# A change to a kernel

A Trainium2 kernel in raw Bass. Each change is traced through the code before it is run; then its result is given, and at the end why.

## The inputs

From the reference program:

~~~python
D_MODEL = 2048
BATCH = 1
SEQ = 256
DEPTH = 2
CHUNK = 64
N_A = max(1, DEPTH // 2)
N_B = DEPTH - N_A
EPS = 1e-6
PLE_DIM = 256
D_FF = 4 * D_MODEL
SSM_EXPAND = 2
D_INNER = SSM_EXPAND * D_MODEL
SSM_HEADDIM = 64
SSM_HEADS = D_INNER // SSM_HEADDIM
SSM_GROUPS = 8
SSM_STATE = 128
CONV_W = 4
GN = SSM_GROUPS * SSM_STATE
CONV_DIM = D_INNER + 2 * GN
IN_PROJ_DIM = D_INNER + CONV_DIM + SSM_HEADS
MLA_HEADS = 16
QK_NOPE = 128
QK_ROPE = 64
QK_HEAD = QK_NOPE + QK_ROPE
V_HEAD = 128
Q_LORA = 512
KV_LORA = 512
ROPE_THETA = 10000.0
Q_BLOCK = 128
kernel_name = 'yoco_mamba2_mla_hybrid'
~~~

The reference program's inputs, by name, type and shape:

~~~text
x: float32 [1, 256, 2048]
p: float32 [2, 1, 256, 256]
positions: int32 [1, 256]
ln_mix: float32 [2, 2048]
ln_mlp: float32 [2, 2048]
mlp_w1: float32 [2, 2048, 8192]
mlp_w2: float32 [2, 8192, 2048]
ple_norm: float32 [2, 2048]
ple_gate_w: float32 [2, 2048, 2048]
ple_proj_w: float32 [2, 256, 2048]
ssm_in_w: float32 [1, 2048, 10304]
ssm_conv_w: float32 [1, 4, 6144]
ssm_conv_b: float32 [1, 6144]
ssm_dt_bias: float32 [1, 64]
ssm_a_log: float32 [1, 64]
ssm_d: float32 [1, 64]
ssm_norm: float32 [1, 4096]
ssm_out_w: float32 [1, 4096, 2048]
kv_in_norm: float32 [2048]
w_dkv: float32 [2048, 512]
ckv_norm: float32 [512]
w_kr: float32 [2048, 64]
w_uk: float32 [512, 2048]
w_uv: float32 [512, 2048]
k_nope_norm: float32 [128]
k_rope_norm: float32 [64]
w_dq: float32 [1, 2048, 512]
cq_norm: float32 [1, 512]
w_uq: float32 [1, 512, 3072]
q_nope_norm: float32 [1, 128]
q_rope_norm: float32 [1, 64]
mla_out_w: float32 [1, 2048, 2048]
~~~

## The kernel

This version passes the check below. Parts that the changes do not touch are left out, as marked.

~~~python
import math
from contextlib import ExitStack
from itertools import chain
import numpy as np
import concourse.bass as bass
from concourse import mybir
F32, F32R, BF16, I32 = mybir.dt.float32, mybir.dt.float32r, mybir.dt.bfloat16, mybir.dt.int32
ALU, ACT, AX = mybir.AluOpType, mybir.ActivationFunctionType, mybir.AxisListType
P = 128
TOK, NT = 256, 2
D = 2048
KT = D // P
# ... lines 13 to 15 left out
D_INNER, HEADS, HDIM, GROUPS, STATE, CONV_W = 2 * D, 64, 64, 8, 128, 4
GW = D_INNER // GROUPS
GH = HEADS // GROUPS
GN = GROUPS * STATE
CONV_TILES = (D_INNER + 2 * GN) // P
COL_Z, COL_X, COL_B = 0, D_INNER, 2 * D_INNER
# ... lines 22 to 28 left out
NB = D // 512
# ... lines 30 to 42 left out
BLOCKS = (4, 4, 3, 3, 3, 3)
X_PAIR, Z_PAIR = "BBABAB", "AABABA"
# ... lines 45 to 49 left out
OUT_TAIL = [[(sum(BLOCKS) + 4 * m + n, "BA"[n % 2]) for n in range(NB)] for m in range(3)]
V_MIX, V_MLP, V_PLE, V_KVIN, V_CKV, V_CQ, V_KN, V_QN = 0, 32, 64, 96, 112, 116, 120, 121
V_CONV = 128
V_SSM = 384
V_ROWS = (V_QN + 1, P, (CONV_W + 1) * CONV_TILES - P, D_INNER // P)
DT, DA, NCS, WGT, SKIP = 0, 2, 4, 6, 8
class Walk:
# ... lines 57 to 60 left out
    def tick(self, name):
        k = self.k.get(name, 0)
        self.k[name] = k + 1
        return k
    def now(self, name, less=0):
        return self.at(name, self.k.get(name, 0) - less)
    def skip(self, name, n=1):
        self.k[name] = self.k.get(name, 0) + n
def trunk_kernel(nc, x, p, positions, ln_mix, ln_mlp, mlp_w1, mlp_w2, ple_norm, ple_gate_w, ple_proj_w,
# ... lines 70 to 73 left out
    with ctx:
        def sb(name, shape, dt=F32):
            return ctx.enter_context(nc.sbuf_tensor(name, shape, dt))
        def sem(name):
            return ctx.enter_context(nc.semaphore(name))
        NH = NT * QUAD
        h = sb("h", [P, NT, D])
        xa_both = sb("xa", [P, KT, 2, TOK], F32R)
        xa = xa_both[:, :, 0], xa_both[:, :, 1]
        ya = sb("ya_hi", [P, KT, TOK], F32R), sb("ya_lo", [P, KT, TOK], F32R)
        ya_bytes = 4 * KT * TOK
        over_ya = [nc.alloc_sbuf_tensor_at(f"rows{n}", [P, 5 * TOK], F32,
                                           offset=nc.sbuf_base - (2 - n) * ya_bytes + 4 * TOK * 11) for n in range(2)]
# ... lines 87 to 92 stand in the diff
        vt = sb("vt", [P, 4 * P])
        bc = sb("bc", [P, 5, 64])
        hq = sb("hq", [P, 10, HEADS])
        cos, sin = sb("cos", [P, NT, HALF]), sb("sin", [P, NT, HALF])
        ssq, rstd = sb("ssq", [P, 6, NT, NB]), sb("rstd", [P, 6, NT])
        power, rstd_sq = sb("power", [P, 7, 16]), sb("rstd_sq", [P, 2, NT])
        r_sb, sq_sb, tmp = sb("r_sb", [P, NT, 512]), sb("sq_sb", [P, NT, 512]), sb("tmp", [P, 4, TOK])
# ... lines 100 to 104 left out
        def part(*shape):
            n, a = math.prod(shape), at[0]
            at[0] += n
            assert at[0] <= SCRATCH, at
            v = scratch[:, a:a + n]
            if len(shape) == 2:
                return v.rearrange("p (a b) -> p a b", a=shape[0])
            if len(shape) == 3:
                return v.rearrange("p (a b c) -> p a b c", a=shape[0], b=shape[1])
            return v
        bct = part(2, GROUPS, TOK)
# ... lines 116 to 123 stand in the diff
        xw_parts = [half[:, 8:10].rearrange("p a t -> p (a t)") for half in ya]
# ... lines 125 to 131 stand in the diff
        carried = tmp[:, 2:4, :].rearrange("p a b -> p (a b)").rearrange("p (a b) -> p a b", a=GH)
        at[0] = 0
        vrows, pos_f, freq = part(4, P), part(NT), part(HALF)
        ang, turns = part(NT, HALF), part(NT, HALF)
        at[0] = late
        pad = [part(NT, HEADS) for _ in range(4)]
        at[0] = 0
        prj, p_sb = part(NT, D), part(NT, PLE)
        at[0] = 0
        qf, sqf = part(NT, QUAD * QH), part(NT, QUAD * QH)
        q8, sq8 = (v.rearrange("p t n -> p (t n)").rearrange("p (n d) -> p n d", d=QH) for v in (qf, sqf))
        ktm, vtm = part(NT, 512), [part(NT, 512), part(NT, 512)]
        k_t, q_t = (v[:, :, :].rearrange("p t n -> p (t n)").rearrange("p (a b) -> p a b", a=QUAD)
                    for v in (r_sb, sq_sb))
        qr_t, kr_t = xa[0][:, 8:12], xa_both[:, 12]
        qrp = part(NT * QUAD, P)
        prob = [part(3 * P), part(3 * P)]
        prob_t = part(3 * P)
        kr_tm = part(NT, ROPE)
        krp = vtm[1][:, 0, :].rearrange("p (s t d) -> p s t d", s=2, t=NT)
        krow_t = prob_t[0:ROPE, 0:TOK]
        ksq = sqf[:, :, 0:512]
        table = [part(NT, HALF) for _ in range(4)]
        acc_a, acc_b = [ctx.enter_context(nc.psum_tensor(f"acc_{n}", [P, 2, 512], F32)) for n in "ab"]
        bank = [acc_a[:, 0], acc_a[:, 1], acc_b[:, 0], acc_b[:, 1]]
        tp = ctx.enter_context(nc.psum_tensor("tp", [P, 4, TOK], F32))
        mid_both = ctx.enter_context(nc.psum_tensor("mid", [P, 2, 512], F32))
        mid = [mid_both[:, 0], mid_both[:, 1]]
        acc = {"A": bank[0:2], "B": bank[2:4], "M": mid}
# ... lines 161 to 163 left out
        halves = {"A": acc_a[:, :, :], "B": acc_b[:, :, :], "M": mid_both[:, :, :],
# ... lines 165 to 173 left out
        s_raw = [sem(f"loaded{n}") for n in range(RAW)]
        s_x0 = [sem(f"x_in0_{n}") for n in range(2)]
        s_x = [None] + [sem(f"x_in{n}") for n in range(1, NB)]
        S = {n: sem(n) for n in (
# ... lines 178 to 198 left out
            "Tv", "vt",
# ... lines 200 to 202 left out
            "dt_x", "dt_e",
            "dt_u", "dt_ln",
            "dt_a", "Tcs",
            "dt_w", "dt_exp",
            "xr",
# ... lines 208 to 215 stand in the diff
            "xd",
            "cst",
            "Tcst",
            "cs_out",
            "csb",
# ... lines 221 to 231 left out
            "Tyt",
# ... lines 233 to 250 left out
            "qrot",
            "Tq", "qt",
            "sc",
            "mx",
            "pe",
# ... lines 256 to 261 stand in the diff
        in_w, out_w = ssm_in_w[0], ssm_out_w[0]
        def c512(start):
            return slice(start, start + 512)
        def row_tiles(weight):
            return weight.rearrange("(r p) n -> p r n", p=P)
# ... lines 267 to 269 left out
        def _(sp):
            w = Walk(sp)
            def load(view, dst=lambda v: v):
                g = w.tick("G")
                if g >= RAW:
                    sp.wait_ge(S["lo"], w.at("G", g - RAW + 1))
                sp.dma_start(dst(raw[:, g % RAW]), view).then_inc(s_raw[g % RAW], 16)
            def unit(weight, cols, r0=0, jobs=None):
                v = row_tiles(weight)
                for k in range(KT // 2):
# ... lines 280 to 298 stand in the diff
                    cols = slice(GW * g, GW * g + GW)
                    for n in range(CONV_W):
                        sp.dma_start(tap_rows[n], ssm_conv_w[0][n, cols].partition_broadcast(P))\
                            .then_inc(S["taps"], 16)
                    for n in range(2):
                        cols = slice(GW * g + TOK * n, GW * g + TOK * n + TOK)
# ... lines 305 to 310 stand in the diff
            sp.dma_start(vrows[0:ln_mix.shape[0] * KT, 0], ln_mix.rearrange("l (a b) -> (l a) b", b=P))\
                .then_inc(S["mix"], 16)
            for k in range(KT // 2):
                first_chunk(k)
                if k in (2, 4):
                    blk = k // 2 + 1
                    sp.dma_start(h[:, :, c512(512 * blk)], x_in[:, :, c512(512 * blk)]).then_inc(s_x[blk], 16)
            for n, v in enumerate((ssm_dt_bias[0], ssm_a_log[0], ssm_d[0], q_rope_norm[0], k_rope_norm)):
                sp.dma_start(bc[:, n], v.partition_broadcast(P)).then_inc(S["loads"], 16)
            sp.dma_start(pos_i[:, :], positions[0].rearrange("(t p) -> p t", p=P),
                         allow_slow_non_contiguous=True).then_inc(S["loads"], 16)
# ... lines 322 to 343 stand in the diff
                for q in range(3):
                    for j in range(1, 4):
                        unit(up, c512(q * D + 512 * j))
                    for n in range(NB):
                        unit(down, c512(512 * n), q * KT)
                    unit(up, c512(q * D + D))
                for j in range(1, 4):
                    unit(up, c512(3 * D + 512 * j))
                for n in range(NB):
                    unit(down, c512(512 * n), 3 * KT)
            def gates(layer):
                v = row_tiles(ple_proj_w[layer])
                for n in range(NB):
                    load(v[:, :, c512(512 * n)])
                for n in range(NB):
                    unit(ple_gate_w[layer], c512(512 * n))
            mlp(0)
            gates(0)
            unit(w_dq[0], c512(0))
            load(row_tiles(w_kr), narrow)
            unit(w_dkv, c512(0))
            uq, uk, uv = row_tiles(w_uq[0]), row_tiles(w_uk), row_tiles(w_uv)
            def q_heads(i):
                for col, cols in ((0, 512), (512, Q2)):
                    for k in range(2):
                        load(uq[:, 2 * k:2 * k + 2, i * (QUAD * QH) + col:i * (QUAD * QH) + col + cols],
                             lambda v, cols=cols: v[:, :, 0:cols])
            def kv_heads(i):
                for v in (uk, uv):
                    for k in range(2):
                        load(v[:, 2 * k:2 * k + 2, c512(i * 512)])
            wo = row_tiles(mla_out_w[0])
# ... lines 376 to 395 left out
            for n in range(NB - 1):
                sp.wait_ge(S["hadd"], done + n)
                sp.dma_start(o[:, :, c512(512 * n)], h[:, :, c512(512 * n)]).then_inc(S["outd"], 16)
            for n, (t, a, b) in enumerate(LAST_PIECES):
                cols = slice(D - 512 + a, D - 512 + b)
                sp.wait_ge(S["hadd"], done + NB - 1 + n)
                sp.dma_start(o[:, t, cols], h[:, t, cols]).then_inc(S["outd"], 16)
            sp.wait_ge(S["outd"], 16 * (NB + 1))
        @block.gpsimd
        def _(pool):
            w = Walk(pool)
            def own(ins):
                ins.then_inc(S["po"], 1)
                w.tick("po")
                pool.wait_ge(S["po"], w.now("po"))
# ... lines 411 to 445 left out
            rows(V_CONV + P, taps[P:CONV_W * CONV_TILES])
            rows(V_CONV + CONV_W * CONV_TILES, row128(ssm_conv_b[0]))
            rows(V_SSM, row128(ssm_norm[0]))
            def root(src, n, dst):
                m = dst.shape[1]
                row = values.index(1.0 / n) if n else 6
                own(pool.tensor_tensor(dst, src, power[:, row, 0:m], ALU.mult))
                own(pool.tensor_tensor(dst, dst, power[:, 1, 0:m], ALU.add))
                return pool.tensor_tensor(dst, dst, power[:, 0, 0:m], ALU.pow)
            def stream_root(n):
                pool.wait_ge(S["sums"], (n + 1) * NB)
                s = ssq[:, n]
                own(pool.tensor_tensor(s[:, :, 0:2], s[:, :, 0:2], s[:, :, 2:4], ALU.add))
                own(pool.tensor_tensor(rstd[:, n], s[:, :, 0], s[:, :, 1], ALU.add))
# ... lines 460 to 465 left out
            pool.wait_ge(S["vt"], 2)
            pool.wait_ge(S["dt_exp"], 1)
            pool.wait_ge(S["si"], 4)
            pool.wait_ge(S["cs_out"], 16 * NT)
            for i in range(GROUPS):
                for b in range(NT):
# ... lines 472 to 481 stand in the diff
                stream_root(n)
            pool.wait_ge(S["rope"], 1)
            pool.wait_ge(S["loads"], 16 * 6)
            ga, gb = (bc[:, 3, c:c + HALF].unsqueeze(1).to_broadcast([P, NT, HALF]) for c in (0, HALF))
            for t, (g, v) in zip(table, ((ga, cos), (gb, sin), (gb, cos), (ga, sin))):
# ... lines 487 to 503 left out
        def _(act):
# ... lines 505 to 520 left out
            def unit(jobs=None, halves=8, cols=512, gains=None):
                before = w.k.get("G", 0)
                for n in range(halves):
                    if gains is None:
                        split(cols)
                    else:
                        split_gained(gains + 2 * n)
                    for job in (jobs or {}).get(n, ()):
                        job(before)
            def take(dst, pair, signal, func=ACT.Copy, n=None, late=0, root=None):
                def job(before):
                    act.wait_ge(S["used"], w.at("G", before + late))
                    for t in range(NT):
                        scale = 1.0 if n is None else rstd[:, n, t:t + 1]
                        last = act.activation(dst(t), acc[pair][t][:, 0:dst(t).free_size()], func, scale=scale)
                    w.tick(signal)
                    last.then_inc(S[signal], 1)
                return job
            def act_hi(dst, src=None, event=None):
                def job(before=None):
                    name = event or "tm"
                    act.wait_ge(S[name], w.at(name, w.tick(name) + 1))
                    w.tick("ahi")
                    act.activation(dst, tmp[:, :, :] if src is None else src, ACT.Copy)\
                        .then_inc(S["ahi"], 1)
                return job
            def squares(src, dst, signal):
# ... lines 548 to 553 left out
                last.then_inc(S[signal], 1)
            def sums(n, blk, event="hadd"):
                def job(before=None):
                    if event == "hadd":
                        act.wait_ge(S["hadd"], w.at("hadd", w.tick("hadd") + 1))
                    squares(lambda t: h[:, t, c512(512 * blk)], lambda t: ssq[:, n, t, blk:blk + 1], "sums")
                return job
            def tiles(dst, blk):
                return dst[0][:, 4 * blk:4 * blk + 4]
# ... lines 563 to 565 left out
            act.dma_start(h[:, :, c512(512)], x_in[:, :, c512(512)]).then_inc(s_x[1], 16)
            act.wait_ge(S["warm"], 1)
            act.activation(junk[:, 0, 0:16], power[:, 0], ACT.Copy)
            def take_narrow(dst, pair, late=1):
                def job(before):
                    act.wait_ge(S["used"], before + late)
                    src = acc[pair][0][0:HEADS, 0:TOK] if pair else dt_psum
                    act.activation(dst, src, ACT.Copy).then_inc(S["nt"], 1)
# ... lines 574 to 584 left out
            def weights(before):
                act.wait_ge(S["dt_w"], 1)
                act.activation(hq[:, WGT:WGT + 2], pad[0], ACT.Exp).then_inc(S["dt_exp"], 1)
            def rows_out(pair):
                return take(lambda t: r_sb[:, t], pair, "xr", n=0)
            def conv_first(taps):
                def job(before=None):
                    act.wait_ge(S["Tc"], w.at("Tc", w.tick("Tc") + 1))
                    for j in range(4):
                        last = act.activation(tmp[:, j], tp[:, j], ACT.Identity,
                                              scale=taps[:, CONV_W - 1, j:j + 1],
                                              bias=taps[:, CONV_W, j:j + 1])
                    w.tick("c0")
                    last.then_inc(S["c0"], 1)
                return job
            def conv_silu(dst, src=None):
                def job(before=None):
                    act.wait_ge(S["cv"], w.at("cv", w.tick("cv") + 1))
                    w.tick("si")
# ... lines 604 to 610 stand in the diff
                    .then_inc(S["cst"], 1)
                act.wait_ge(S["cst"], 1)
                for t in range(NT):
                    act.dma_start(cs_dram[t].rearrange("(h l) -> h l", l=P), cs_t[:, t]).then_inc(S["cs_out"], 16)
            def decays(before=None):
# ... lines 616 to 618 left out
            def cb_between(before=None):
# ... lines 620 to 624 left out
            def y_sums(before=None):
                act.wait_ge(S["yg"], w.at("yg", w.tick("yg") + 1))
                squares(lambda t: sq_sb[:, t], lambda t: ysum[:, t:t + 1], "ys")
            def gate_z(pair, g):
                silu = take(lambda t: sz[:, t], pair, "sz", func=ACT.Silu, n=0)
                def job(before):
                    if g:
                        act.wait_ge(S["act"], NB + 1 + g)
                    silu(before)
                return job
            def conv_jobs(pair, taps, dst):
                return {3: [rows_out(pair)], 5: [conv_first(taps)], 7: [conv_silu(dst)]}
            static = taps_t[:, :, D_INNER // P:]
            def x_sums(blk):
                def job(before=None):
                    for arrived in s_x0 if blk == 0 else (s_x[blk],):
                        act.wait_ge(arrived, 16)
                    sums(0, blk, None)()
                return job
            def first_hi(blk):
                return act_hi(tiles(xa, blk), first_tmp[blk])
            def half_hi(m):
                return act_hi(xa[0][:, 2 * m:2 * m + 2], tmp[:, 2 * m:2 * m + 2])
# ... lines 648 to 651 left out
            for n in range(4):
                if n == 2:
                    weights(None)
                jobs = conv_jobs("BA"[n % 2], static[:, :, 4 * n:4 * n + 4],
                                 bct[:, n // 2, 4 * (n % 2):4 * (n % 2) + 4])
                if n == 0:
                    late_silu = jobs[7]
                    jobs = {1: [rope_sines], 2: [take_narrow(dt_t, None, 0)], 3: jobs[3], 5: [softplus], 6: jobs[5]}
                if n == 1:
                    jobs[2] = late_silu
# ... lines 662 to 679 stand in the diff
            def mlp(layer, pp, first):
                n = 1 + 3 * layer
                def middle(j):
                    def second_term(before):
                        act.wait_ge(S["used"], before)
                        for m, half in enumerate((pp[0] + "M", "T" + pp[1])[j % 2]):
                            w.tick("r")
                            act.activation(k_t[:, 2 * m:2 * m + 2], halves[half][:, :, TOK:2 * TOK], ACT.Copy)                                .then_inc(S["r"], 1)
                    return {3: [second_term], 5: [act_hi(tiles(ya, j), q_t, "sq")]}
# ... lines 689 to 694 left out
                w.skip("hadd", 3 * NB)
# ... lines 696 to 698 left out
                for j in range(3):
                    jobs = {5: [sums(n + 1, j), act_hi(tiles(xa, j))]}
                    if j == 2:
                        jobs[0] = [act_hi(pt[0][:, :, :], tp[:, 0:2, :], "Tp")]
                    unit(jobs)
            def gates(layer, pp):
                n = 2 + 3 * layer
                def product(j):
                    return take(lambda t: prj[:, t, c512(512 * j)], (pp[0], "M", pp[1], "M")[j], "pj", late=j + 1)
                def gate(j):
                    take_gate = take(lambda t: r_sb[:, t], pp[j % 2], "gs", ACT.Sigmoid, n)
                    def job(before):
                        if layer and j:
                            act.wait_ge(S["hadd"], w.at("hadd", w.tick("hadd") + 1))
                        take_gate(before)
# ... lines 714 to 740 left out
            def take_c(dst, pair, col):
                def job(before):
                    act.wait_ge(S["rs"], 4)
                    if pair:
                        take(dst, pair, "ev", n=3)(before)
                        act.wait_ge(S["ev"], w.now("ev"))
                    else:
                        act.wait_ge(S["Tn"], 2)
                        for t in range(NT):
                            last = act.activation(dst(t), tbank[:, t * ROPE:(t + 1) * ROPE], ACT.Copy,
                                                  scale=rstd[:, 3, t:t + 1])
                        last.then_inc(S["kt"], 1)
                        act.wait_ge(S["kt"], 1)
                    squares(dst, lambda t: small[:, col + t:col + t + 1], "csq")
# ... lines 755 to 772 left out
            def squared(dst, src, sums_read):
                act.wait_ge(S["ev"], w.now("ev"))
# ... lines 775 to 951 left out
        def _(dve):
            w = Walk(dve)
            def own(ins):
                ins.then_inc(S["dv"], 1)
                w.tick("dv")
                dve.wait_ge(S["dv"], w.now("dv"))
            def on(event, n=None):
                dve.wait_ge(S[event], w.at(event, w.tick(event) + 1))
            def signal(ins, event):
                w.tick(event)
                ins.then_inc(S[event], 1)
# ... lines 963 to 974 left out
            def unit(jobs=None, halves=8, cols=512, gains=None):
                before = w.k.get("G", 0)
                for n in range(halves):
                    if gains is None:
                        rest(cols)
                    else:
                        rest_gained(gains + 2 * n)
                    for job in (jobs or {}).get(n, ()):
                        job(before)
            def tiles(dst, blk):
                return dst[0][:, 4 * blk:4 * blk + 4], dst[1][:, 4 * blk:4 * blk + 4]
            def lo(dst, src=None):
                def job(before=None):
                    on("ahi")
                    signal(dve.tensor_tensor(dst[1], tmp[:, :, :] if src is None else src,
                                             dst[0].bitcast(F32), ALU.subtract), "act")
                return job
            def gain(col, event="Th"):
                def job(before=None):
                    on(event)
                    g = vt[:, col:col + 4]
                    dve.wait_ge(S["act"], w.now("act"))
                    signal(dve.tensor_tensor(tmp[:, :, :], tp[:, :, :],
                                             g.unsqueeze(2).to_broadcast([P, 4, TOK]), ALU.mult), "tm")
                return job
            def add_scaled(pair, blk, layer):
                def job(before):
                    dve.wait_ge(S["used"], w.at("G", before))
                    for t in range(NT):
                        v = h[:, t, c512(512 * blk)]
                        last = dve.scalar_tensor_tensor(v, acc[pair][t][:, :], rstd_sq[:, layer, t:t + 1], v,
                                                        ALU.mult, ALU.add)
                    signal(last, "hadd")
                return job
            def add(pair, blk, late=0):
                def job(before):
                    dve.wait_ge(S["used"], w.at("G", before + late))
                    for t in range(NT):
                        v = h[:, t, c512(512 * blk)]
                        last = dve.tensor_tensor(v, acc[pair][t][:, :], v, ALU.add)
                    signal(last, "hadd")
                return job
            on("Tv")
            dve.tensor_copy(vt[:, V_MIX:V_MLP], mix_psum[:, 0:V_MLP - V_MIX]).then_inc(S["vt"], 1)
            dve.wait_ge(S["vt"], 1)
            def other_rows(before):
# ... lines 1021 to 1024 left out
                last.then_inc(S["vt"], 1)
                dve.wait_ge(S["vt"], 2)
# ... lines 1027 to 1045 left out
            def blocks(*steps):
                return lambda before: [step(blk) for step, blk in steps]
            def rope_angles(before):
# ... lines 1049 to 1064 left out
                dve.tensor_scalar(turns, turns, -1.0, math.pi / 2, ALU.mult, ALU.add).then_inc(S["rope_arg"], 1)
# ... lines 1066 to 1074 left out
            def dt_log(before):
                dve.wait_ge(S["dt_e"], 1)
                own(dve.tensor_scalar(pad[2], pad[1], 1.0, None, ALU.add))
                dve.tensor_scalar(hq[:, WGT:WGT + 2], pad[2], -1.0, TINY, ALU.add, ALU.add).then_inc(S["dt_u"], 1)
# ... lines 1079 to 1087 left out
            def dt_sums(before):
                dve.wait_ge(S["Tcs"], 1)
                cs = tbank[:, 0:NT * HEADS].rearrange("p (t n) -> p t n", t=NT)
                for t in range(NT):
                    dve.tensor_copy(hq[:, SKIP + t], bc[:, 2])
                own(dve.tensor_scalar(hq[:, NCS:NCS + 2], cs, -1.0, None, ALU.mult))
                dve.tensor_tensor(pad[0][:, 0], tbank[:, 2 * HEADS:3 * HEADS], hq[:, NCS], ALU.add)
                dve.tensor_copy(pad[0][:, 1], cs[:, 1]).then_inc(S["dt_w"], 1)
            def conv_taps(taps, lags):
                def job(before=None):
                    if lags[0] == 1:
                        on("c0")
                    for d in lags:
                        for j in range(4):
                            v = tmp[:, j, d:TOK]
                            last = dve.scalar_tensor_tensor(v, tp[:, j, 0:TOK - d],
                                                            taps[:, CONV_W - 1 - d, j:j + 1], v,
                                                            ALU.mult, ALU.add)
                        if d < lags[-1]:
                            own(last)
                    if lags[-1] == CONV_W - 1:
                        signal(last, "cv")
                    else:
                        own(last)
                return job
            def heads(v, kind):
                return hqg[:, kind].unsqueeze(2).to_broadcast([P, GH, HDIM])
            def parameters(before=None):
                on("gp")
            def exponents(before=None):
                dve.wait_ge(S["csb"], w.at("csb", w.tick("csb")) * (16 * NT) + 16 * NT)
                for b in range(NT):
                    for n in range(GH):
# ... lines 1121 to 1147 stand in the diff
                for t in range(NT):
                    v = r_sb[:, t].rearrange("p (h d) -> p h d", h=GH)
                    last = dve.tensor_tensor(xdt[:, t], v, heads(v, DT + t), ALU.mult)
                    dve.tensor_tensor(y4[:, t], v, heads(v, SKIP + t), ALU.mult)
                own(last)
                signal(dve.tensor_tensor(xw, xdt[:, 0], heads(xw, WGT), ALU.mult), "xd")
            def decay_cb(before=None):
                on("off")
# ... lines 1156 to 1160 left out
                on("ex")
                for b in range(NT):
                    v = cbd[:, b].unsqueeze(1).to_broadcast([P, GH, P])
                    last = dve.tensor_tensor(dec[b], v, dec[b], ALU.mult)
                signal(last, "mm")
            def y_gate(before=None):
                on("Ty")
                dve.tensor_tensor(carried, tbank.rearrange("p (h d) -> p h d", h=GH),
                                  heads(carried, WGT + 1), ALU.mult)
                for t in range(NT):
                    last = dve.tensor_tensor(sq_sb[:, t], mid[t][:, :], sq_sb[:, t], ALU.add)
                own(last)
                own(dve.tensor_tensor(y4[:, 1], y4[:, 1], carried, ALU.add))
                on("sz")
                signal(dve.tensor_tensor(sq_sb[:, :, :], sq_sb[:, :, :], sz, ALU.mult), "yg")
            def y_norm(before=None):
                on("yr")
                for t in range(NT):
                    last = dve.tensor_scalar(sq_sb[:, t], sq_sb[:, t], yroot[:, t:t + 1], None, ALU.mult)
# ... lines 1180 to 1185 stand in the diff
                return lo(tiles(ya, slot), y_scaled)
            def before_out(job, back=8):
                return lambda before: job(before - back)
            static = taps_t[:, :, D_INNER // P:]
            half_gain(0)
            unit({0: [blocks((half_lo, 0), (half_gain, 1))], 1: [blocks((half_lo, 1), (first_gain, 1))],
                  2: [blocks((first_lo, 1), (first_gain, 2))], 3: [blocks((first_lo, 2))],
                  4: [blocks((first_gain, 3))], 5: [blocks((first_lo, 3)), other_rows]})
            rest()
            for n in range(4):
# ... lines 1196 to 1198 left out
                    late_taps = [conv_taps(taps, (2,))], [conv_taps(taps, (3,))]
                    jobs = {1: [rope_angles], 3: [dt_row], 5: [dt_log], 7: [conv_taps(taps, (1,))]}
                if n == 1:
                    jobs[0], jobs[1] = late_taps
                    jobs[2] = [dt_sums]
# ... lines 1204 to 1227 stand in the diff
                  5: [adds[2][0]], 7: [gain(V_MLP), adds[2][1]]})
            def mlp(layer, pp, first):
                def middle(j):
                    def square(before):
                        for m, half in enumerate((pp[0] + "M", "T" + pp[1])[j % 2]):
                            on("r")
                            v = k_t[:, 2 * m:2 * m + 2]
                            signal(dve.tensor_tensor(v, halves[half][:, :, 0:TOK], v, ALU.add), "u")
                        dve.wait_ge(S["u"], w.now("u"))
                        signal(dve.scalar_tensor_tensor(q_t, k_t, 0.0, k_t, ALU.max, ALU.mult), "sq")
                    return {3: [square], 5: [lo(tiles(ya, j), q_t)]}
# ... lines 1239 to 1248 left out
                for j in range(3):
                    jobs = {3: [add_scaled(pp[j % 2], j, layer)], 5: [gain(V_PLE + 16 * layer + 4 * j)], 6: [lo(tiles(xa, j))]}
# ... lines 1251 to 1253 left out
            def gates(layer, pp):
                def gated(j):
                    def job(before):
                        on("gs")
                        if j == 0:
                            dve.wait_ge(S["pj"], 4 * layer + 4)
                        own(dve.tensor_tensor(r_sb[:, :, :], r_sb[:, :, :], prj[:, :, c512(512 * j)], ALU.mult))
                        v = h[:, :, c512(512 * j)]
                        signal(dve.tensor_tensor(v, v, r_sb[:, :, :], ALU.add), "hadd")
# ... lines 1263 to 1289 left out
            def normal_cq(before):
                normalised(r_sb, 6, 1).then_inc(S["cn"], 1)
# ... lines 1292 to 1382 left out
            normalised(sq_sb, 8, 3).then_inc(S["cn"], 1)
# ... lines 1384 to 1490 left out
                  3: [gain(V_MLP + 16)], 4: [lo(tiles(xa, 0)), lambda before: out_add("B", 1, 61)],
                  5: [gain(V_MLP + 20)], 6: [lo(tiles(xa, 1)), lambda before: out_add("A", 2, 63)]}, halves=7)
# ... lines 1493 to 1496 left out
        def _(pe):
# ... lines 1498 to 1506 left out
            def on(event):
                pe.wait_ge(S[event], w.at(event + "'", w.tick(event + "'") + 1))
# ... lines 1509 to 1542 left out
            def unit(x, pair, event, jobs=None, need=None):
                hold(pair, event)
                for n in range(8):
                    if need and n % 2 == 0:
                        pe.wait_ge(S["act"], w.at("act", need[n // 2]))
                    chunk(x, 2 * n, pair, n == 0, n == 7)
                    for job in (jobs or {}).get(n, ()):
                        job()
# ... lines 1551 to 1561 left out
                def job():
                    if updates:
                        pe.wait_ge(S["hadd"], updates)
                    if scaled:
                        hold_scaled()
                    else:
                        hold("T", "act")
                    flip(lambda j, t: h[:, t, 512 * blk + P * j:512 * blk + P * j + P], feature, 4, NT)\
                        .then_inc(S["Th"], 1)
# ... lines 1571 to 1629 left out
            def cumulative():
# ... lines 1631 to 1634 left out
                pe.matmul(tbank[:, NT * HEADS:(NT + 1) * HEADS], upper[:, P - 1:P].to_broadcast([P, P]),
                          hq[:, DA], start=True, stop=True).then_inc(S["Tcs"], 1)
            def turn_rows():
                on("xr")
                hold("T", "cv")
                flip(lambda j, t: r_sb[:, t, P * j:P * j + P], feature, 4, NT).then_inc(S["Tc"], 1)
# ... lines 1641 to 1661 left out
            def turn_y():
# ... lines 1663 to 1665 left out
                flip(lambda j, t: sq_sb[:, t, P * j:P * j + P], feature, 4, NT).then_inc(S["Tyt"], 1)
            def out_piece(blocks, jobs):
                for m, (u, pair) in enumerate(blocks):
                    g, n = divmod(u, NB)
                    if n == 0:
                        pe.wait_ge(S["act"], NB + 2 + g)
# ... lines 1672 to 1677 left out
            pe.wait_ge(S["vt"], 2)
# ... lines 1679 to 1780 left out
                def job():
                    src = (r_sb, sq_sb)[n]
                    pe.wait_ge(S["cn"], 2 * n + 1)
                    if n:
                        w.skip("act")
                        hold("T", "act")
                    else:
                        hold_scaled()
                    flip(lambda j, t: src[:, t, P * j:P * j + P], feature, 4, NT).then_inc(S["Th"], 1)
# ... lines 1790 to 1853 left out
            def weigh(i, j):
                if j == 0:
                    pe.wait_ge(S["ev"], ev_heads + 4 * i + 4)
                pe.wait_ge(S["ptc"], w.now("ptc"))
# ... lines 1858 to 1930 left out
~~~

## The check

Each version is built for the chip and then run in the instruction-level simulator with its race detector on. The run must end, and the outputs must be finite and agree with the reference within bounds. A version can fail by a data race, a semaphore race, a deadlock, NaN or inf, wrong values, a read of memory that it has not written, or a refusal by the build. The simulator fills memory that was never written with NaN and refuses most reads of bytes that still belong to an earlier tile. The race detector takes semaphore waits and drains, with what follows from them, as order. Queue order serves between TensorE's matmuls and transposes, except in the row-tile case below; on another engine it does not order a compute instruction's write after an earlier compute instruction's read, whatever the distance. It also counts as data races, when nothing orders them, two engines on one PSUM bank and 32-partition quadrant, reads included; two matmuls from different row tiles of one tiling mode into one bank and quadrant; and two Pool instructions in which different Q7 cores both read or both write the same 16 partitions, the cores being counted from each operand's start partition. A wait on an engine's compute instruction covers its earlier compute instructions. Most reads of SBUF or PSUM bytes last written under another tensor's name are refused, padding included.

## Change 1, to the kernel above

~~~diff
--- before.py
+++ after.py
@@ -87,6 +87,7 @@
         raw = sb("raw", [P, RAW, 2, 512])
         w_hi, w_lo = sb("w_hi", [P, SPL, 2, 512], F32R), sb("w_lo", [P, SPL, 2, 512], F32R)
         pt = sb("pt_hi", [P, 2, TOK], F32R), sb("pt_lo", [P, 2, TOK], F32R)
+        over_pt = nc.alloc_sbuf_tensor_at("rows_pt", [P, NT, 512], F32, offset=nc.sbuf_base - 4 * NT * 512)
         ident, upper = sb("ident", [P, P]), sb("upper", [P, P])
         identb = sb("identb", [P, P], BF16)
         amask = sb("amask", [P, 3 * P], BF16)
@@ -116,8 +117,8 @@
         late = at[0]
         dec_all = part(NT * GH * P)
         dec = [dec_all[:, b * GH * P:(b + 1) * GH * P].rearrange("p (h l) -> p h l", h=GH) for b in range(NT)]
-        shifted = part(NT, 512)
-        xdt = shifted.rearrange("p t (h d) -> p t h d", h=GH)
+        xdt_rows = part(NT, 512)
+        xdt = xdt_rows.rearrange("p t (h d) -> p t h d", h=GH)
         sz = part(NT, 512)
         bg, cbd = part(2, TOK), part(NT, P)
         cbo = [half[:, 10, 0:P] for half in ya]
@@ -125,7 +126,8 @@
         tap_rows = [rows[:, n:n + 512] for rows in over_ya for n in (0, 512)]
         bias_rows = [rows[:, 1024:1280] for rows in over_ya]
         y_scaled = sz.rearrange("p t n -> p (t n)").rearrange("p (a b) -> p a b", a=4)
-        horner = tmp[:, :, :].rearrange("p (t a) n -> p t (a n)", t=NT)
+        lagged = [None, xdt_rows, over_pt[:, :, :], sq_sb[:, :, :]]
+        conv = tmp[:, :, :].rearrange("p (t a) n -> p t (a n)", t=NT)
         hqg, gng, ysum, yroot = part(10, GH), part(4), part(NT), part(NT)
         y4 = sq_sb[:, :, :].rearrange("p t (h d) -> p t h d", h=GH)
         xw = tmp[:, 0:2, :].rearrange("p a b -> p (a b)").rearrange("p (a b) -> p a b", a=GH)
@@ -208,8 +210,8 @@
             "Tc",
             "c0",
             "taps",
-            "hz",
-            "sh",
+            "zero",
+            "gg",
             "cv",
             "si",
             "gp",
@@ -256,6 +258,7 @@
             "pn",
             "Tpt", "ptc",
             "To")}
+        s_lag = [None] + [sem(f"lagged{n}") for n in range(1, CONV_W)]
         x_in = x[0].rearrange("(t p) n -> p t n", p=P)
         block = ctx.enter_context(nc.Block())
         taps_t = vt[:, V_CONV:V_CONV + 5 * CONV_TILES].rearrange("p (k c) -> p k c", k=CONV_W + 1)
@@ -280,19 +283,6 @@
                     load(v[:, r0 + 2 * k:r0 + 2 * k + 2, cols])
                     for job in (jobs or {}).get(k, ()):
                         job()
-            def out_blocks_in(blocks, jobs=None):
-                v = row_tiles(out_w)
-                for m, (u, _) in enumerate(blocks):
-                    g, n = divmod(u, NB)
-                    for k in range(2):
-                        load(v[:, 4 * g + 2 * k:4 * g + 2 * k + 2, c512(512 * n)])
-                        for job in (jobs or {}).get(2 * m + k, ()):
-                            job()
-            def shift():
-                sp.wait_ge(S["hz"], w.tick("hz") + 1)
-                for a, b in ((0, 112), (112, P - 1)):
-                    sp.dma_start(shifted[a + 1:b + 1], horner[a:b]).then_inc(S["sh"], 16)
-                sp.dma_start(shifted[0:1, 1], horner[P - 1:P, 0]).then_inc(S["sh"], 16)
             def conv_rows(g):
                 def job():
                     sp.wait_ge(S["cv"], 4 + g)
@@ -305,6 +295,12 @@
                         sp.dma_start(bias_rows[n], ssm_conv_b[0][cols].partition_broadcast(P))\
                             .then_inc(S["taps"], 16)
                 return job
+            def out_blocks_in(blocks):
+                v = row_tiles(out_w)
+                for u, _ in blocks:
+                    g, n = divmod(u, NB)
+                    for k in range(2):
+                        load(v[:, 4 * g + 2 * k:4 * g + 2 * k + 2, c512(512 * n)])
             first = row_tiles(in_w)
             def first_chunk(k):
                 load(first[:, 2 * k:2 * k + 2, c512(COL_B)])
@@ -322,22 +318,15 @@
             load(row_tiles(in_w)[:, :, COL_DT:COL_DT + HEADS], narrow)
             for n in range(1, 4):
                 unit(in_w, c512(COL_B + 512 * n))
-            unit(in_w, c512(COL_X))
-            unit(in_w, c512(COL_Z), jobs={3: [conv_rows(0)]})
-            unit(in_w, c512(COL_X + GW), jobs={5: [shift], 7: [shift]})
-            unit(in_w, c512(COL_Z + GW), jobs={1: [shift], 3: [conv_rows(1)]})
+            for g in range(2):
+                unit(in_w, c512(COL_X + GW * g))
+                unit(in_w, c512(COL_Z + GW * g), jobs={3: [conv_rows(g)]})
             for r, blocks in enumerate(OUT_ROUNDS):
-                x_cols, z_cols = c512(COL_X + GW * (r + 2)), c512(COL_Z + GW * (r + 2))
-                if len(blocks) == 4:
-                    out_blocks_in(blocks, {5: [shift], 7: [shift]})
-                    unit(in_w, x_cols, jobs={1: [shift]})
-                else:
-                    out_blocks_in(blocks, {5: [shift]})
-                    unit(in_w, x_cols, jobs={1: [shift], 3: [shift]})
-                unit(in_w, z_cols, jobs={3: [conv_rows(r + 2)]})
-            out_blocks_in(OUT_TAIL[0], {5: [shift], 7: [shift]})
-            out_blocks_in(OUT_TAIL[1], {1: [shift]})
-            out_blocks_in(OUT_TAIL[2])
+                out_blocks_in(blocks)
+                unit(in_w, c512(COL_X + GW * (r + 2)))
+                unit(in_w, c512(COL_Z + GW * (r + 2)), jobs={3: [conv_rows(r + 2)]})
+            for blocks in OUT_TAIL:
+                out_blocks_in(blocks)
             def mlp(layer):
                 up, down = mlp_w1[layer], mlp_w2[layer]
                 unit(up, c512(0))
@@ -472,10 +461,16 @@
                     pool.dma_start(dec_all[:, b * GH * P:(b + 1) * GH * P],
                                    cs_dram[b, i * (GH * P):(i + 1) * (GH * P)].partition_broadcast(P))\
                         .then_inc(S["csb"], 16)
+                pool.tensor_copy(hqg, hq[:, :, i * GH:(i + 1) * GH])
+                pool.tensor_copy(bg, bct[:, :, i:i + 1, :].rearrange("p a o t -> p (a o) t")).then_inc(S["gp"], 1)
+                if i == 0:
+                    pool.memset(lagged[2][0:2, 0], 0.0)
+                pool.memset(lagged[1][0:1, 0], 0.0)
+                if i:
+                    pool.wait_ge(S["Tyt"], i)
+                pool.memset(lagged[3][0:3, 0], 0.0).then_inc(S["zero"], 1)
                 pool.wait_ge(S["tm"], i + NB + 1)
-                pool.tensor_copy(bg, bct[:, :, i:i + 1, :].rearrange("p a o t -> p (a o) t"))
-                pool.tensor_copy(hqg, hq[:, :, i * GH:(i + 1) * GH])
-                pool.tensor_copy(gng, vt[:, V_SSM + 4 * i:V_SSM + 4 * i + 4]).then_inc(S["gp"], 1)
+                pool.tensor_copy(gng, vt[:, V_SSM + 4 * i:V_SSM + 4 * i + 4]).then_inc(S["gg"], 1)
                 pool.wait_ge(S["ys"], i + 1)
                 root(ysum, GW, yroot).then_inc(S["yr"], 1)
             for n in (1, 2):
@@ -604,7 +599,21 @@
                     act.activation(dst, tmp[:, :, :] if src is None else src, ACT.Silu).then_inc(S["si"], 1)
                 return job
             def x_silu(before=None):
-                conv_silu(r_sb[:, :, :], horner)()
+                conv_silu(r_sb[:, :, :], conv)()
+            def lag(n):
+                for a, b in ((0, 112), (112, P - n)):
+                    act.dma_start(lagged[n][a + n:b + n], r_sb[a:b, :, :]).then_inc(s_lag[n], 16)
+                act.dma_start(lagged[n][0:n, 1], r_sb[P - n:P, 0]).then_inc(s_lag[n], 16)
+            def lags(before=None):
+                act.wait_ge(S["xr"], w.now("xr"))
+                lag(1)
+                lag(2)
+            def last_lag(before=None):
+                if w.tick("turned"):
+                    act.wait_ge(S["Tyt"], w.now("turned") - 1)
+                else:
+                    act.wait_ge(S["cs_out"], 16 * NT)
+                lag(3)
             def cumulative_out(before):
                 act.wait_ge(S["Tcst"], 1)
                 act.activation(cs_t, tflat[0:HEADS, 0:TOK].rearrange("p (t l) -> p t l", t=NT), ACT.Copy)\
@@ -662,18 +671,19 @@
                 if n == 2:
                     jobs[4] = [cumulative_out]
                 unit(jobs)
-            unit({4: [rows_out("B")]})
-            unit({3: [gate_z("A", 0)], 4: [x_silu], 5: [decays], 7: [cb_between]})
-            unit({4: [y_sums, rows_out("B")]})
+            unit({4: [rows_out("B"), lags], 5: [last_lag]})
+            unit({3: [gate_z("A", 0)], 4: [x_silu], 5: [decays], 6: [cb_between]})
+            unit({3: [y_sums], 4: [rows_out("B"), lags]})
             for r in range(GROUPS - 2):
                 z_before = ("A" + Z_PAIR)[r]
                 if r == 0:
-                    unit({1: [act_hi(tiles(ya, 0), y_scaled)], 3: [gate_z(z_before, 1)], 4: [x_silu]})
+                    unit({0: [last_lag], 1: [act_hi(tiles(ya, 0), y_scaled)], 3: [gate_z(z_before, 1)], 5: [x_silu]})
                 else:
-                    unit({3: [gate_z(z_before, r + 1)], 5: [x_silu]}, halves=2 * BLOCKS[r])
-                unit({2: [decays], 4: [cb_between]})
-                unit({2: [y_sums], 4: [rows_out(X_PAIR[r])], 6: [act_hi(tiles(ya, (r + 1) % 2), y_scaled)]})
-            unit({3: [gate_z("A", GROUPS - 1)], 4: [decays], 5: [x_silu]})
+                    unit({1: [decays], 3: [gate_z(z_before, r + 1)], 5: [x_silu]}, halves=2 * BLOCKS[r])
+                unit({1: [decays] if r == 0 else [], 3: [cb_between]})
+                unit({2: [y_sums], 4: [rows_out(X_PAIR[r]), lags],
+                      6: [last_lag, act_hi(tiles(ya, (r + 1) % 2), y_scaled)]})
+            unit({1: [decays], 3: [gate_z("A", GROUPS - 1)], 5: [x_silu]})
             unit({0: [cb_between], 5: [y_sums]})
             w.skip("hadd", 4 * (GROUPS - 1))
             unit({0: [act_hi(tiles(ya, 1), y_scaled)], 7: [sums(1, 0), act_hi(tiles(xa, 0))]})
@@ -1121,27 +1131,25 @@
                         last = dve.tensor_scalar(dec[b][:, n], dec[b][:, n], hqg[:, NCS + b, n:n + 1], 0.0,
                                                  ALU.subtract, ALU.max)
                 signal(last, "sg")
-            def horner_step(n):
-                tap = tap_rows[n].unsqueeze(1).to_broadcast([P, NT, 512])
+            def conv_step(n):
+                tap = tap_rows[CONV_W - 1 - n].unsqueeze(1).to_broadcast([P, NT, 512])
                 def job(before=None):
                     if n == 0:
                         on("xr")
                         dve.wait_ge(S["taps"], 16 * (CONV_W + 2) * (w.tick("taps") + 1))
-                        dve.memset(shifted[0:1, 0], 0.0)
-                    else:
-                        dve.wait_ge(S["sh"], 48 * (w.tick("sh") + 1))
-                    last = dve.tensor_tensor(horner, r_sb[:, :, :], tap, ALU.mult)
-                    if n:
-                        own(last)
-                        last = dve.tensor_tensor(horner, horner, shifted, ALU.add)
-                    if n < CONV_W - 1:
-                        signal(last, "hz")
+                        own(dve.tensor_tensor(conv, r_sb[:, :, :], tap, ALU.mult))
                         return
+                    if n == 1:
+                        on("zero")
+                    dve.wait_ge(s_lag[n], 48 * (w.tick(f"lag{n}") + 1))
+                    own(dve.tensor_tensor(lagged[n], lagged[n], tap, ALU.mult))
+                    last = dve.tensor_tensor(conv, conv, lagged[n], ALU.add)
                     own(last)
-                    for m, row in enumerate(bias_rows):
-                        v = horner[:, :, TOK * m:TOK * m + TOK]
-                        last = dve.tensor_tensor(v, v, row.unsqueeze(1).to_broadcast([P, NT, TOK]), ALU.add)
-                    signal(last, "cv")
+                    if n == CONV_W - 1:
+                        for m, row in enumerate(bias_rows):
+                            v = conv[:, :, TOK * m:TOK * m + TOK]
+                            last = dve.tensor_tensor(v, v, row.unsqueeze(1).to_broadcast([P, NT, TOK]), ALU.add)
+                        signal(last, "cv")
                 return job
             def x_dt(before=None):
                 on("si")
@@ -1180,6 +1188,7 @@
                 signal(last, "yn")
             def y_gain(before=None):
                 on("Tyt")
+                on("gg")
                 signal(dve.tensor_tensor(y_scaled, tp[:, :, :], gng.unsqueeze(2).to_broadcast([P, 4, TOK]), ALU.mult),
                        "tm")
             def y_lo(slot):
@@ -1204,24 +1213,24 @@
                 unit(jobs)
             w.skip("xr", 4)
             w.skip("si", 4)
-            j0, j1, j2, j3 = (horner_step(n) for n in range(CONV_W))
-            unit({5: [j0], 7: [j1]})
-            unit({0: [parameters, exponents], 1: [j2], 3: [j3], 5: [x_dt], 7: [decay_cb]})
-            unit({3: [y_gate], 5: [j0, y_norm], 7: [j1]})
+            c0, c1, c2, c3 = (conv_step(n) for n in range(CONV_W))
+            unit({5: [c0], 7: [parameters, exponents]})
+            unit({0: [c1], 1: [c2], 3: [c3], 5: [x_dt], 7: [decay_cb]})
+            unit({2: [y_gate], 5: [c0, y_norm]})
             for r, blocks in enumerate(OUT_ROUNDS):
                 adds = [add(pair, u % NB, 2 * m + 2) for m, (u, pair) in enumerate(blocks)]
                 late = 2 * len(blocks)
                 if r == 0:
-                    unit({0: [y_gain], 1: [j2], 2: [y_lo(0)], 3: [j3], 5: [adds[0]], 7: [adds[1]]})
+                    unit({0: [y_gain], 1: [y_lo(0)], 2: [c1, c2], 4: [c3], 5: [adds[0]], 7: [adds[1]]})
                 elif len(blocks) == 4:
-                    unit({1: [j2], 3: [j3], 5: [adds[0]], 7: [adds[1]]})
+                    unit({0: [c1], 1: [c2], 3: [c3], 5: [adds[0]], 7: [adds[1]]})
                 else:
-                    unit({1: [j2], 3: [j3], 5: [adds[0]]}, halves=6)
-                unit({0: [parameters, exponents], 1: [before_out(adds[-2], late)], 2: [x_dt],
+                    unit({0: [c1], 1: [c2], 3: [c3], 5: [adds[0]]}, halves=6)
+                unit({0: [parameters, exponents] if r == 0 else [], 1: [before_out(adds[-2], late)], 2: [x_dt],
                       3: [before_out(adds[-1], late)], 4: [decay_cb]})
-                unit({1: [y_gate], 3: [y_norm], 5: [j0], 6: [y_gain], 7: [y_lo((r + 1) % 2), j1]})
+                unit({1: [y_gate], 3: [y_norm], 5: [c0], 6: [y_gain], 7: [y_lo((r + 1) % 2), parameters, exponents]})
             adds = [[add(pair, u % NB, 2 * m + 2) for m, (u, pair) in enumerate(blocks)] for blocks in OUT_TAIL]
-            unit({0: [parameters, exponents], 1: [j2], 3: [j3], 5: [adds[0][0]], 6: [x_dt], 7: [adds[0][1]]})
+            unit({0: [c1], 1: [c2], 3: [c3], 5: [adds[0][0]], 6: [x_dt], 7: [adds[0][1]]})
             unit({1: [before_out(adds[0][2]), decay_cb], 3: [before_out(adds[0][3])], 4: [y_gate],
                   5: [adds[1][0]], 6: [y_norm], 7: [adds[1][1], y_gain]})
             unit({0: [y_lo(1)], 1: [before_out(adds[1][2])], 3: [before_out(adds[1][3])],
~~~

### Trace

1. Hunks in order.
- `over_pt`: a view `[P, NT, 512]` F32 placed 4096 bytes below `sbuf_base`, just after `pt`.
- `shifted` becomes `xdt_rows`. `lagged` = none, `xdt_rows`, `over_pt`, `sq_sb`. `horner` becomes `conv` on `tmp`.
- Semaphores `hz`, `sh` go; `zero`, `gg` and three `s_lag` come.
- SP loses `shift`. The load order stays the same.
- Pool: `hqg` and `bg` move ahead of the `tm` wait. There are new memsets, and `gng` signals `gg`.
- ACT: `lag`, `lags`, `last_lag`; `decays`, `cb_between`, `y_sums`, `x_silu` move.
- DVE: `conv_step` replaces `horner_step`, `y_gain` waits `gg`, and `exponents` and `y_gate` move.

2. Does `over_pt` cover only `pt`? Each half is 2*256*4 = 2048 bytes, so both are 4096, and the view is 2*512*4 = 4096. It starts at `pt_hi` and ends at the end of `pt_lo`. The printed writer of `pt[0]` is `act_hi(pt[0]..., "Tp")` in the MLP phase, after all groups, and it writes under its own name before use. No space is added.

3. Is each lagged buffer complete? For n=3 the DMAs write rows 3..114 and 115..127 (both t), then rows 0..2 of t=1 from `r_sb[125:128, 0]`. Rows 0..2 of t=0 are left to `pool.memset(lagged[3][0:3, 0], 0.0)`. For n=1 and n=2 the same sum holds. `lagged[2]` is zeroed only at i=0, but the DMAs never touch those rows, and `lagged[n] * tap` leaves 0 there. `lagged[1]` and `lagged[3]` are dirtied by `xdt` and `y4`, and both are zeroed again every group. No byte is unwritten.

4. Arithmetic: lag 0 takes `tap_rows[3]`, lag n takes `tap_rows[3 - n]`. `conv_taps` uses `CONV_W - 1 - d` for lag d, which is the same mapping. The bias is added once at n=3 after `own(last)`. The values agree.

5. Counts. `lag(n)` gives 3*16 = 48 and DVE waits `48 * (tick + 1)`: 48 for group 0, 192 for group 3, 384 for group 7. Could DMAs of the next group fill an earlier wait? ACT issues the next `lags` after `y_sums`, which waits `yg`, and DVE signals `yg` only after all lag waits of the former group. The increments cannot mix.

6. WAR on `xdt_rows`. `lag(1)` of group g writes where PE read `xdt` of g-1. ACT job 4 `rows_out, lags` follows `y_sums` at 3 (group 1) or 2 (rounds). `y_sums` waits `yg`, set after DVE `on("Ty")`. Pool's memset follows `pool.wait_ge(S["ys"], i)` of the former trip, on the same chain. That closes if the matmuls that read `xdt` precede `Ty`. `y_gate` reads `mid[t]` after that wait, so they do.

7. WAR on `over_pt`: group g-1's last reads precede `cv`, and ACT waited `cv` in `x_silu` before it issues the next `lag(2)`. DMA issue follows the ACT wait, so queue order is not relied on.

8. WAR on `sq_sb`. PE's flip reads it and increments `Tyt`. In `last_lag`, the first tick returns 0 and takes the `cs_out` wait of 32. The second has `now("turned") - 1` = 1, the third 2, the eighth 7. Group g needs flips of groups 0..g-1, that is g. Pool waits `Tyt` >= i likewise. Pool's rows and the DMA's rows are disjoint. Is group 0 safe against earlier `sq_sb` users? Pool has passed `si` 4 and `cs_out`; ACT waits for `cs_out` 32 in `last_lag`. DVE's `x_dt` writes `y4` after its own completed `conv_step(3)`.

9. WAR on `r_sb`: `x_silu` overwrites it. It waits `cv`, which DVE signals after all three `s_lag` waits, so all DMA reads have landed. `rows_out` of the next group comes after `yg`, past `x_dt`.

10. WAR on `tmp`: `c0` of group g+1 writes `conv`, following `decay_cb` and `y_gate`, so `off` covers ACT's read of `xw` and `carried` is finished by `own`. For group 0, the static `conv_silu` read of `tmp` is earlier on ACT than the `xr` that `c0` awaits.

11. Pool's moves. `hqg` for i is overwritten after `ys` i, and its last DVE reader `y_gate` precedes `yg`. `bg` is read by PE before `Ty`. `gng` keeps the `tm` wait: i=0 needs 5, i=1 needs 6, the first `y_gain`. The reader waits `on("gg")`. PE's own waits for the cb products are among lines 1641 to 1661, left out. If they leaned on `gp` implying `tm`, an order on the T bank would be gone; no printed line shows it.

12. Could Pool and DVE lock? In r=0, DVE does `y_gain` at 0 (`Tyt` 1, `gg` 1), `y_lo` at 1, then `c1` awaits `zero` 2. Pool needs `ys` 1, `Tyt` 1. These are met earlier. `exponents` for group 2 at job 7 of the x unit needs `gp` 3, after `ys` 2 and `yr`, and both `y_norm` and `y_gain` are behind it. Pool stays ahead.

13. Job totals: `exponents` 1 + 1 + 6 = 8; `decays` 1 + 1 + 5 + 1 = 8; `c0`, `lags`, `last_lag` 1 + 1 + 6 = 8; `x_silu`, `cb_between`, `y_sums` 1 + 6 + 1 = 8. ACT `decays` for group 2 runs at job 1 of round 1, after DVE's job 7 of round 0.

14. Taps: `conv_rows(g)` waits `cv` 4+g after load 3 of the z unit. For g=1, `c3` of group 0 runs at job 3 of the x1 unit, before DVE needs z1 loads beyond 3. With `shift` gone, SP has fewer waits. `gate_z(z_before, 1)` needs `act` 6, given by `y_lo(0)` at job 1.

15. Does the earlier `y_gate` at job 2 (was 3) in the z1 unit block PE? DVE waits `Ty` having made halves 0..2. If PE issues `Ty` only after half 3, that is a deadlock. PE's schedule is left out. In the rounds `y_gate` already sat at job 1, so early `Ty` placements exist, but this one is not shown. ACT's `last_lag` at job 0 of r=0 needs `Tyt` 1, the same need as DVE's unmoved `y_gain` at job 0.

16. Operands: Pool memsets start at partition 0 in SBUF. DVE takes SBUF F32 operands starting in one quadrant. The ACT-issued DMAs have partition in dim 0 and no cast, as the Trainium skill's DMA page requires for HWDGE. Five semaphores for two stays modest.

17. Weighing. The riskiest new access is `lag(3)` writing `sq_sb`, closed by `act.wait_ge(S["Tyt"], w.now("turned") - 1)` and, for `r_sb`, by the `s_lag` waits before `cv`. The residual doubt is the unseen PE placement for `y_gate` and the T bank. No printed line shows a fault, so the forecast is a pass.

Verdict before the run: it passes the check (chance of passing: 75 in 100).

### Result

The version passed the check.

## Why change 1 passed

A near version failed with a data race:

~~~text
RaceCondition: Single-core race (core 0)
WRITE(sq_sb) without proper synchronization with prior op READ(sq_sb) that updates cs_out to 16, but this WRITE only waited on cs_out >= 0. Both are SDMA packets (numbered per (queue, engine) ring, over the whole run, in the order their producers registered them): prior is packets on HWDGE queue of Activation (qActDynamicHW) engines 0,1,2,3,4,5,6,7,8,9,10,11,12,13,14,15 (#3 on engine 0); current is packets on HWDGE queue of Activation (qActDynamicHW) engines 0,1,2,3,4,5,6,7,8,9,10,11,12,13,14,15 (#11 on engine 0): the two DMAs spray these bytes over their engines differently (or the simulator  [cut]
[cut]
~~~

From that version to this one:

~~~diff
--- before.py
+++ after.py
@@ -612,4 +612,6 @@
                 if w.tick("turned"):
                     act.wait_ge(S["Tyt"], w.now("turned") - 1)
+                else:
+                    act.wait_ge(S["cs_out"], 16 * NT)
                 lag(3)
             def cumulative_out(before):
~~~

The easiest place to break is the first `lag(3)`. It writes `lagged[3]`, which is `sq_sb[:, :, :]`, before any flip has raised `Tyt`. The near version had no `else` there and failed on a WRITE(sq_sb) against a prior READ(sq_sb) that "updates cs_out to 16". The printed DMAs raising `cs_out` are `act.dma_start(cs_dram[t].rearrange(...), cs_t[:, t])`, so `cs_t` very likely lies in `sq_sb`; its definition is left out.

Both DMAs were issued from ACT. The message gives as a reason that they spray the bytes over their engines differently, or an alternative that is cut off, and the Trainium skill's DMA page says nothing orders DMAs across the 16 engines, so sharing a queue does not order this write after that read where the two fall on different engines. Pool's own `pool.wait_ge(S["cs_out"], 16 * NT)` orders Pool's memset, but it does not hold ACT. The added `act.wait_ge(S["cs_out"], 16 * NT)` waits for 32, the full count of both exports, before `lag(3)`. Later calls take `act.wait_ge(S["Tyt"], w.now("turned") - 1)`, values 1 to 7, which cover the transposes of earlier groups.

The rule comes from the message and that page: for DMA packets on other rings, a DMA's read of a buffer is over once its full completion count has been waited for. What the missing wait would do on a chip was not run.

The trace in hindsight. The forecast was right. Step 8 decided it: it recorded that the first tick "takes the `cs_out` wait of 32". It never said that the wait guards the `cs_t` export's read of `sq_sb`, since that alias is on left-out lines, and step 17 credited the `Tyt` branch as the closing line instead.

Step 12 is false in "at job 7 of the x unit": those `exponents` sit in a round's third unit, which runs over the z loads.

The pass settles the doubts of steps 11 and 15, the cb products' waits on PE and `y_gate` at job 2, for the simulator; both rested on left-out PE lines.

To carry over. When a change makes a DMA write into a reused buffer, check the first trip apart from the loop: an earlier DMA issued by the same engine may still be reading those bytes, and unless the read and the write of each byte fall on one ring, sharing a queue does not close that; a wait for its full completion count does.
